# Modulated block with GLU feed-forwards, gated delta-rule branch and windowed attention

A Trainium2 kernel in Tile, and a series of changes to it. Each change is traced through the code, then its result is given.

The kernel runs two gated feed-forward stages around a middle stage that combines a chunked gated delta rule with windowed attention over tokens and context. Most large products split each operand into a high and a low `F32R` part and add three matmuls in PSUM; `Stream` loads and splits weights ahead of their use. The delta-rule part forms `gram` matrices, inverts their diagonal blocks in `base_inverse`, reloads those through the DRAM buffer `rd` in `inverse`, and scans, while `turn` interleaves projection work on TensorE. `attend` then takes one head pair at a time in four steps `b`, with `between` and the gated products filling gaps. Tile derives the waits between conflicting accesses, and the order in which tiles of one tag take their slots, from the accesses in trace order, and `tc.issue_after` adds issue-order edges on one engine.

## The inputs

The reference program's inputs, by name, type and shape:

~~~text
x: float32 [1, 512, 1024]
c: float32 [1, 1024]
ctx: float32 [1, 256, 1024]
c_ctx: float32 [1024]
w_ada: float32 [1, 1024, 9216]
b_ada: float32 [1, 9216]
ln_g: float32 [1, 3, 1024]
ln_b: float32 [1, 3, 1024]
ffn1_w_in: float32 [1, 1024, 5632]
ffn1_w_out: float32 [1, 2816, 1024]
w_in: float32 [1, 1024, 5648]
na_rpb: float32 [1, 8, 15, 31]
gdn_conv_w: float32 [1, 5, 1536]
gdn_a_log: float32 [1, 2, 4]
gdn_dt_bias: float32 [1, 2, 4]
gdn_norm_w: float32 [1, 128]
w_pa: float32 [1, 512, 1024]
w_pb: float32 [1, 512, 1024]
w_o: float32 [1, 1024, 1024]
ffn2_w_in: float32 [1, 1024, 5632]
ffn2_w_out: float32 [1, 2816, 1024]
~~~

## The kernel

This version passes the check below. Parts that the changes do not touch are left out, as marked.

~~~python
from contextlib import nullcontext
import math
from contextlib import ExitStack
import numpy as np
import concourse.bass as bass
import concourse.tile as tile
from concourse import mybir
F32 = mybir.dt.float32
F32R = mybir.dt.float32r
AF = mybir.ActivationFunctionType
ALU = mybir.AluOpType
AX = mybir.AxisListType.X
PSUM = bass.MemoryType.PSUM
DRAM = bass.MemoryType.DRAM
P = 128
D = 1024
KT = D // P
NX = 512
NCT = 256
NF = 22
HF = NF // 2
EPS = 1e-6
ALPHA = 2.0 ** 0.25
NEG = -1.0e30
NA_C0 = (0, 8, 24, 32)
FWD_CH = (0, 1, 2, 3, 4, 5)
BWD_CH = (1, 0, 5, 4, 3, 2)
MSTR = P * P + P
C_MF = 0
C_MB = 128
C_U = 256
C_L = 384
C_SL = 512
C_SF = 640
C_N = 768
SEC = {"qa": 0, "ka": 512, "va": 1024, "q": 1536, "k": 2048, "v": 2560, "z": 3072, "ab": 3584, "ga": 3600, "gb": 4624}
# ... lines 37 to 43 left out
WIN_COLS, WIN_IDX = _win_index()
def body(ctx, tc, I, out, dbg=None):
    nc = tc.nc
    V, S, G, T = nc.vector, nc.scalar, nc.gpsimd, nc.tensor
    dbg = dbg or {}
    def pool(name, side="left", space=None):
        kw = dict(name=name, bufs=1, reuse_waits="tile")
        if space is not None:
            kw["space"] = space
        else:
            kw["side"] = side
        g = tc.tile_pool(**kw)
        st = ExitStack()
        p = st.enter_context(g)
        return p, st.close
    uid = [0]
    def tl(p, shape, tag, bufs=1, dt=F32):
        uid[0] += 1
        return p.tile(list(shape), dt, name=f"{tag}_{uid[0]}", tag=tag, bufs=bufs)
    def tt(e, o, a, b, op):
        e.tensor_tensor(o, a, b, op)
# ... lines 65 to 89 left out
    def ln_stats(sp, src):
# ... lines 91 to 95 left out
        return mv, rsqrt_eps(sp, mv[:, 1:2], 1, eng=V)
    def ln_norm(sp, dst, src, act=False, eng=V):
        mv, rs = ln_stats(sp, src)
        if act:
# ... lines 100 to 102 left out
        else:
            eng.tensor_scalar(dst, src[:], mv[:, 0:1], rs[:, 0:1], op0=ALU.subtract, op1=ALU.mult)
    def split(src, hi, lo, behind=()):
        with tc.issue_after(behind[0]) if behind and behind[0] else nullcontext():
            S.copy(hi, src)
        with tc.issue_after(behind[1]) if behind else nullcontext():
            marks["lo"] = V.tensor_tensor(lo, src, hi.bitcast(F32), ALU.subtract).ins
    def to_u(tp, pp, xn, uh, ul, c0, scale, shift, tag="u32", behind=()):
        u32 = tl(tp, [P, KT, P], tag)
        for hb in range(2):
# ... lines 113 to 123 left out
        def __init__(self, wp, srcs, bufs, ahead):
            self.wp, self.srcs, self.bufs, self.ahead = wp, list(srcs), bufs, ahead
            self.q, self.i, self.extra, self.raw, self.behind = [], 0, {}, None, {}
        def fill(self, n):
            while len(self.q) < n and self.i < len(self.srcs):
                src, p, bufs, rp, rb = self.srcs[self.i], self.wp, self.bufs, self.wp, self.bufs
                if isinstance(src, tuple):
                    if src[1] not in self.extra:
                        return
                    p, bufs, rp, rb = self.extra[src[1]]
                    src = src[0]
                c = src.shape[-1]
                raw = self.raw() if self.raw else tl(rp, [P, D], "wr", rb)
                marks["raw"] = nc.sync.dma_start(raw[:, 0:c], src).ins
                hi = tl(p, [P, D], "wh", bufs, F32R)
                lo = tl(p, [P, D], "wl", bufs, F32R)
                split(raw[:, 0:c], hi[:, 0:c], lo[:, 0:c], self.behind.get(self.i, ()))
                self.q.append((hi, lo))
                self.i += 1
        def get(self, ahead=None):
            self.fill((self.ahead if ahead is None else ahead) + 1)
            return self.q.pop(0)
    def mm3(ps, wh, wl, uh, ul, nk=KT):
        for k in range(nk):
            mm3k(ps, wh, wl, uh, ul, k, nk)
    def mm3k(ps, wh, wl, uh, ul, k, nk=KT):
        a, b = wh[:, k * P:k * P + P], wl[:, k * P:k * P + P]
        T.matmul(ps, a, uh[:, k, :], start=(k == 0), stop=False)
        T.matmul(ps, a, ul[:, k, :], start=False, stop=False)
        marks["mm"] = T.matmul(ps, b, uh[:, k, :], start=False, stop=(k == nk - 1)).ins
    def down(pp, ws, hs, ntt, kl, pre=(), between=None, after=None, pieces=0, post=(), n=None):
        banks = [[tl(pp, [P, 512], "ps", 8) for _ in range(2)] for _ in range(ntt)]
        done = [0] * ntt
        def one(i, t, wh, wl, cols=((0, 0, 512), (1, 0, 512)), first=None, last=None):
            hh, hl = hs[i]
            if first is None:
                first, last = done[t] == 0, done[t] == nk - 1
                done[t] += 1
            sl = slice(t * P, (t + 1) * P)
            for j, (a, b) in enumerate(((hh, wh), (hh, wl), (hl, wh))):
                for d, c0, c1 in cols:
                    T.matmul(banks[t][d][:, c0:c1], a[:, sl], b[:, d * 512 + c0:d * 512 + c1], start=first and j == 0, stop=last and j == 2)
        nk = n or len(hs)
        n = nk - len(pre) - len(post)
        for j, (i, w) in enumerate(list(pre) + [(i, None) for i in range(n - kl)]):
            w = w or ws.get()
            for t in range(ntt):
                one(i, t, *w)
            if between:
                between(j)
        tail = list(post)
        if kl:
            ws.fill(kl)
            tail = [(i, ws.get(0)) for i in range(n - kl, n)] + tail
        if tail:
            for t in range(ntt):
                if pieces and t == ntt - 1:
                    n = 1024 // pieces
                    for c in range(0, 1024, n):
                        for j, (i, w) in enumerate(tail):
                            one(i, t, *w, ((c // 512, c % 512, c % 512 + n),), False, j == len(tail) - 1)
                    continue
                for j, (i, w) in enumerate(tail):
                    one(i, t, *w)
                    if after:
                        after(t, j, banks[t])
        return banks, tail
    def to_row(t, pp, cols, row):
        ps = tl(pp, [8, P], "ps", 8)
        T.transpose(ps[:], cols, ident)
        S.activation(t[:], ps[:], AF.Copy, scale=0.5)
        nc.sync.dma_start(row, t[:])
    def bcast_row(dst, row):
        nc.sync.dma_start(dst[:], row.rearrange("k p -> (k p)")[None].broadcast_to([P, D]))
    def load_ln(p, i):
        g = tl(p, [P, D], "lng")
        b = tl(p, [P, D], "lnb")
        nc.sync.dma_start(g[:], I["ln_g"][i:i + 1, :].broadcast_to([P, D]))
        nc.sync.dma_start(b[:], I["ln_b"][i:i + 1, :].broadcast_to([P, D]))
        return g, b
    def post_ln(sp, t, g, b):
        mv, rs = ln_stats(sp, t)
        V.scalar_tensor_tensor(t[:], t[:], mv[:, 0:1], g[:], op0=ALU.subtract, op1=ALU.mult)
        marks["x2"] = V.scalar_tensor_tensor(t[:], t[:], rs[:, 0:1], b[:], op0=ALU.mult, op1=ALU.add).ins
# ... lines 208 to 214 left out
    def glu(tp, pa, pb, n, hh, hl):
        s = tl(tp, [P, NX], "fs", 2)
        S.activation(s[:, 0:n], pa[:], AF.Silu)
        gated_by[0] = V.tensor_tensor(s[:, 0:n], s[:, 0:n], pb[:], ALU.mult).ins
        split(s[:, 0:n], hh[:, 0:n], hl[:, 0:n])
    def dot_cols(tp, raw, crow, col, c, alone=False):
        pr = raw if alone else tl(tp, [P, D], "adap")
        V.scalar_tensor_tensor(pr[:], raw[:], 1.0, crow, op0=ALU.mult, op1=ALU.mult, accum_out=col[:, c:c + 1])
# ... lines 223 to 245 left out
    def secs(col, s):
        return col[:, s * 8:s * 8 + 8]
    wp, close_wp = pool("w")
    WB = 2
# ... lines 250 to 254 left out
    CX = 384
# ... lines 256 to 269 left out
    def raw1():
        raws[0] += 1
        k = raws[0] % 5
        return tl(tp, [P, D], "wr") if k == 0 else tl(tp, [P, D], "ra", 2) if k > 2 else tl(wp, [P, D], "wr", WB)
    def rows(w, ks):
        return [w[k * P:(k + 1) * P, :] for k in ks]
    def tok_src(kind, t):
        return I["x" if kind == "x" else "ctx"][t * P:(t + 1) * P, :]
# ... lines 278 to 293 left out
    def order1():
        t = lambda fs: [I["up1"][2 * f + j] for f in fs for j in range(2)]
        dn = lambda a, b: rows(I["dn1"], range(a, b))
        o = t(range(F0, N1)) + t(range(N1)) + dn(0, N1) + dn(0, N1 - 2)
        return [(w, "x") if j % 3 == 1 else w for j, w in enumerate(o)]
    def h_x():
        h = tl(hxp, [P, 2, NX], "hx", N1, F32R)
        return h[:, 0], h[:, 1]
    def h_c():
        h = tl(hcp, [P, 2, NCT], "hc", N1, F32R)
        return h[:, 0], h[:, 1]
# ... lines 305 to 307 left out
    PSB = [2]
# ... lines 309 to 332 left out
    def start_mm(i, k):
        (wh, wl), ps, sl = w0[i], acc0[i][:], slice(k * P, (k + 1) * P)
        T.matmul(ps, wh[:, sl], uxh[:, k, :], start=(k == 0), stop=False)
        T.matmul(ps, wh[:, sl], uxl[:, k, :], start=False, stop=False)
        T.matmul(ps, wl[:, sl], uxh[:, k, :], start=False, stop=(k == KT - 1))
# ... lines 338 to 363 left out
    def rows_out(p, tag, bufs):
        while rows_due:
            to_row(tl(p, [P, 512], tag, bufs)[0:8, 0:P], pp, *rows_due.pop(0))
    def ada_step(n=1, behind="lo"):
        marks["dot"] = marks[behind]
        for _ in range(n):
            next(ada, None)
# ... lines 371 to 403 left out
    class Seven:
        def __init__(self, f):
# ... lines 406 to 408 left out
            nc.sync.dma_start(self.rb[:], I["up1"][2 * f + 1])
        def keep(self, src, hi, lo, ns):
            split(src, hi, lo)
            for j, n in enumerate(ns):
                c = slice(512 * j, 512 * j + 512)
                self.w[n] = hi[:, c], lo[:, c]
        def prep_a(self):
            self.keep(self.ra[:], tl(wx, [P, D], "wh", 1, F32R)[:], tl(wx, [P, D], "wl", 1, F32R)[:], (1, 2))
# ... lines 417 to 421 left out
        def prep_3(self):
            s = sraw[0]
            V.tensor_tensor(s[:, D:], self.ra[:, 512:], s[:, 512:D], ALU.subtract)
            self.keep(s[:, D:], tl(tp, [P, 512], "fs", 2, F32R)[:], tl(tp, [P, 512], "fs", 2, F32R)[:], (3,))
        def prep_b(self):
            ra, rb = self.ra, self.rb
            V.tensor_tensor(rb[:, 0:512], ra[:, 0:512], rb[:, 0:512], ALU.subtract)
            self.keep(rb[:], tl(wp, [P, D], "wh", WB, F32R)[:], tl(wp, [P, D], "wl", WB, F32R)[:], (7, 4))
# ... lines 430 to 466 left out
    def load_g(w):
        g[:] = [tl(tp, [P, 512], "fs", 2) for _ in range(2)]
        row = gates[(w, 2)].rearrange("k p -> (k p)")[None]
        for d in range(2):
            nc.sync.dma_start(g[d][:], row[:, d * 512:(d + 1) * 512].broadcast_to([P, 512]))
# ... lines 472 to 490 left out
    NHX = 9
# ... lines 492 to 498 left out
    def raw2():
        raws2[0] += 1
        return tl(tp, [P, D], "wr") if raws2[0] % 2 else tl(sgp, [P, D], "wr")
# ... lines 502 to 528 left out
    def spread(p, src, nm):
        sq = tl(p, [P, D], "sq")
        ss = tl(p, [P, 1], "ss", 4)
        S.activation(sq[:], src[:], AF.Square, bias=nm[:, 0:1], accum_out=ss[:, 0:1])
        return rsqrt_eps(p, ss[:, 0:1], 1, 1.0 / D)
# ... lines 534 to 550 left out
    def u2(p, pp, kind, t, y):
        uh, ul, col = (uxh, uxl, colx) if kind == "x" else (uch, ucl, colc)
        to_u(p, pp, y, uh, ul, t * P, secs(col, 4), secs(col, 3))
    wp2, close_wp2 = pool("w1b")
    NT = 4
# ... lines 556 to 561 left out
    def h_load(t, src):
        nc.sync.dma_start(t[:, 1].bitcast(F32), src)
        split(t[:, 1].bitcast(F32), t[:, 0], t[:, 1])
        return t[:, 0], t[:, 1]
    def h_split(n):
        while len(hx) < min(n, N2):
            hx.append(h_load(tl(hxp, [P, 2, NX], "hx", NHX, F32R), hd[len(hx), :, 0:NX]))
    def h_split_c(n):
        while len(hc) < min(n, N2):
            hc.append(h_load(tl(hcp, [P, 2, NCT], "hc", N2, F32R), hd[len(hc), :, NX:]))
# ... lines 572 to 603 left out
    def between(j):
        if j in FIN1:
            t = FIN1.index(j)
            u2(fc, pp, "x", t, finish1(fc, "x", t, accx[t], nms[t]))
    def after(t, j, banks):
        if j == NT - 1:
            nms.append(evac1(lp, banks, x1c[t], x1c[t], gc))
# ... lines 611 to 615 left out
    FILLS = [(n, 0) for n in ("qa", "ka", "va")] + [(n, m) for m in range(8) for n in ("ga", "gb")]
# ... lines 617 to 638 left out
    def win_w(name, m):
        assert next(names) == (name, m)
        return ws.get()
# ... lines 642 to 647 left out
    def win_c(w):
        pc = tl(pm, [P, NCT], *PMB)
        mm3(pc[:], w[0], w[1], uch, ucl)
        return pc
    def fill_spill(p, name, m, dst, parts=1):
        w = win_w(name, m)
        px = tl(pm, [P, NX], *PMB)
# ... lines 655 to 697 left out
    NR = 3
# ... lines 699 to 761 left out
    def conv(px, pc, j):
        C = tl(ga_, [P, 772], "convc", 2)
        R = convr[cvn[0] % NR]
# ... lines 765 to 773 left out
        return C
    def to_tok(C, lo, n):
        ps = tl(pg, [P, n, P], "pg", 5)
        for t in range(n):
            T.transpose(ps[:, t, :], C[:, lo + t * P:lo + (t + 1) * P], ident)
        return ps
    def l2n(ps, dst, n):
        sq = tl(ga_, [P, 4, P], "sq", 2)
        S.activation(sq[:, 0:n], ps[:], AF.Square)
# ... lines 783 to 785 left out
        V.tensor_tensor(dst, ps[:], rs[:, :, None].to_broadcast([P, n, P]), ALU.mult)
    def rot(kn, dst):
        t1 = tl(ga_, [P, 4, P], "t1")
        t2 = tl(ga_, [P, 4, P], "t2")
# ... lines 790 to 796 left out
    def unit_k(h):
        w = win_w("k", h)
        C = conv(win_x(w), win_c(w), 4 + h)
# ... lines 800 to 812 left out
    def unit_v(h):
        w = win_w("v", h)
        C = conv(win_x(w), win_c(w), 8 + h)
# ... lines 816 to 819 left out
    def unit_q(h):
        C = conv(win_x(win_w("q", h)), None, h)
# ... lines 822 to 831 left out
    def unit_kc(m):
        pc = win_c(win_w("ka", m))
        c = tl(ga_, [P, NCT], "vsc", 2)
        S.copy(c[:], pc[:])
        nc.sync.dma_start(kcd[m], c[:])
        yield
    def unit_vc(m):
        pc = win_c(win_w("va", m))
        c = tl(ga_, [P, NCT], "vsc", 2)
        S.copy(c[:], pc[:])
        yield
        ps = tl(pg, [P, 2, P], "pg", 5)
# ... lines 844 to 849 left out
    for m in range(4):
        for _ in fill_spill(ga_, "z", m, zd):
            pass
        if m > 1:
# ... lines 854 to 858 left out
    next(units[0])
    with tc.issue_after(marks["mm"]):
        T.matmul(tl(pp, [P, 512], "ps", 8)[:, 0:64], uxh[:, 0, 0:P], uxh[:, 0, 0:64], start=True, stop=True)
    u2(fc, pp, "c", 1, ys[1])
    close_fc()
# ... lines 864 to 872 left out
    close_wa()
    ws.ahead = 1
    close_uc()
    close_pg()
    close_pm()
    pm, close_pm = pool("pmb", space=PSUM)
    pgq, close_pgq = pool("pgb", space=PSUM)
    PMB[:] = "pm", 2
    gq, close_gq = pool("gq")
    spool, done = [gq], [0]
    gb_, close_gb = pool("gbase", "right")
    FS, N0, NKQ, NLATE = 4, 2, 2, 3
    RATE = {"g": (2, 3.0, 0.7), "l": (7.2,), "i": (1.5, 0, 0), "s": (0.7, 0.9, 0.5)}
    NBT, NAT, NT6, NTT = 8, 8, 1, 2
    last = [None]
    def mm(*a, **k):
        last[0] = T.matmul(*a, **k).ins
    def mt(*a):
        last[0] = T.transpose(*a).ins
    def fill_steps():
        dst = {"qa": qad, "ka": kad, "va": vad, "ga": gad, "gb": gbd}
        for n, m in FILLS:
            for _ in fill_spill(spool[0], n, m, dst[n], FS):
                done[0] += 1
                yield
    fills, due = fill_steps(), [0.0]
    def turn(kind, i):
        due[0] += RATE[kind][i]
        while due[0] >= 1:
            due[0] -= 1
            with tc.issue_after(last[0]):
                next(fills, None)
    def mats_of(s):
        return [(0, FWD_CH[s], 0), (0, FWD_CH[s], 1), (1, BWD_CH[s], 0), (1, BWD_CH[s], 1)]
    kqd = tl(dp, [2, 2, 2, P, 512], "kqd")[:]
    kk01 = {}
    def products(p, s):
        def one(n, a, o):
            if s == 1:
                return [kk01[p][:, m ^ 2] for m in range(4)]
            if s < 4:
                t = tl(pgq, [P, 4, P], "pq", 2)
                for m, (d, c, i) in enumerate(mats_of(s)):
                    mm(t[:, m, :], kT[2 * p + i][:, c], a[2 * p + i][:, c - o], start=True, stop=True)
                if s == 0:
                    kk01[p] = t
                else:
                    u = tl(gb_, [P, 4, P], "kq", NKQ)
                    S.copy(u[:], t[:])
                    nc.sync.dma_start(kqd[n, s - 2, p], u[:].rearrange("p m c -> p (m c)"))
            else:
                t = tl(gb_, [P, 4, P], "kq", NKQ)
                for h in range(2):
                    nc.sync.dma_start(t[:, 2 * h:2 * h + 2].rearrange("p m c -> p (m c)"), kqd[n, 5 - s, p, :, 256 * (1 - h):256 * (2 - h)])
            return t
        yield one(0, kT, 0)
        for _ in range(1 if s > 1 else 4 * s * p):
            turn("g", s // 2)
        if s >= 2:
            yield one(1, qT, 2)
            turn("g", s // 2)
    def decay_place(s, p):
        if s == 2 or s < 2 and p == 1:
            a = 2 * (s == 2)
            return oaccs[p if s == 2 else s][:, a:a + 2].rearrange("p a b c -> p (a b) c")
        return tl(gb_, [P, 4, P], "Dt", 2)[:]
    def gram(p, s, bd, g):
        mats = mats_of(s)
        Dt = decay_place(s, p)
        nc.sync.dma_start(Dt[:], bass.AP(gcd.tensor, gcd.offset + (4 * s + 2 * p) * P, [[0, P], [24 * P, 2], [1, 2 * P]]))
        for m, (d, c, i) in enumerate(mats):
            msk = cst[:, (C_MF if d == 0 else C_MB):][:, 0:P]
            with tc.issue_after(marks["At" if s > 3 else "Bt"]) if s > 1 else nullcontext():
                V.scalar_tensor_tensor(Dt[:, m], Dt[:, m], gcum[:, d, s, 2 * p + i:2 * p + i + 1], msk, op0=ALU.subtract, op1=ALU.add)
        S.activation(Dt[:], Dt[:], AF.Exp)
        Bt, At = tl(gq, [P, 4, P], "Bt", NBT), None
        for n, t in enumerate(products(p, s)):
            if n == 0:
                for m, (d, c, i) in enumerate(mats):
                    b = V.scalar_tensor_tensor(Bt[:, m], t[m] if s == 1 else t[:, m], beta[:, d, s, 2 * p + i:2 * p + i + 1], Dt[:, m], op0=ALU.mult, op1=ALU.mult)
                if s < 2:
                    marks["Bt"] = b.ins
                nc.sync.dma_start(bass.AP(bd.tensor, bd.offset + g * MSTR, [[P, P], [4 * MSTR, 4], [1, P]]), Bt[:])
            else:
                At = tl(gq, [P, 4, P], "At", NAT)
                a = V.tensor_tensor(At[:], t[:], Dt[:], ALU.mult)
                if s < 4:
                    marks["At"] = a.ins
        return Bt, At
    def base_inverse(bd, rd):
        L = tl(gb_, [P, 32, 32], "L")
        tr = tl(gb_, [64, 32, 32], "Ltr")
        Xt = tl(gb_, [P, 16, 32], "Xt", 2)
        G.memset(Xt[:], 0.0)
        for q in range(4):
            G.memset(Xt[32 * q:32 * q + 32].rearrange("p c k -> p (c k)")[:, q % 2:512:34], 1.0)
        st = 32 * P + 32
        for q in range(4):
            dst = tr[32 * q:32 * q + 32] if q < 2 else L[32 * q:32 * q + 32]
            nc.sync.dma_start(dst, bass.AP(bd.tensor, bd.offset + (q // 2) * 8 * MSTR, [[st, 32], [P, 32], [1, 32]]))
        S.copy(L[0:64].rearrange("p r c -> p c r"), tr[:])
        G.memset(L[:].rearrange("p r c -> p (r c)")[:, 0:1024:33], -1.0)
        for i in range(1, 32):
            c = (i + 1) // 2
            t = tl(gb_, [P, 16, 32], "bt")
            V.tensor_tensor(t[:, 0:c, 0:i + 1], L[:, i:i + 1, 0:i + 1].to_broadcast([P, c, i + 1]), Xt[:, 0:c, 0:i + 1], ALU.mult)
            V.tensor_reduce(Xt[:, 0:c, i], t[:, 0:c, 0:i + 1], AX, ALU.add, negate=True)
            if i % 4 == 0:
                yield
        nc.sync.dma_start(bass.AP(rd.tensor, rd.offset, [[512, P], [1, 512]]), Xt[:].rearrange("p c k -> p (c k)"))
        yield
    T6s = [tl(gq, [P, 8, 64], f"T6{i}") for i in range(NT6)]
    Tts = [tl(gq, [P, 8, P], f"Tt{i}") for i in range(NTT)]
    for t in T6s + Tts:
        G.memset(t[:], 0.0)
    inv_n = [0]
    def inverse(bi, st, rd, Bts):
        T0 = tl(gq, [P, 8, 32], "T0", 2)
        T1 = tl(gq, [P, 8, 32], "T1", 2)
        for dst, d in ((T1, 0), (T0, 1)):
            for q in range(2):
                nc.sync.dma_start(dst[q:P:2, 4 * d:4 * d + 4], bass.AP(rd.tensor, rd.offset + (2 * d + q) * 16384 + st * 2048, [[32, 64], [2 * 2048, 4], [1, 32]]))
        fl = lambda t, m: t[:, m:m + 4].rearrange("p m c -> p (m c)")
        V.transpose(fl(T0, 0), fl(T1, 0))
        V.transpose(fl(T1, 4), fl(T0, 4))
        blk = [slice(32 * b, 32 * b + 32) for b in range(4)]
        T6, Tt = T6s[inv_n[0] % NT6], Tts[inv_n[0] % NTT]
        inv_n[0] += 1
        sysm = lambda b: slice(0, 4) if b % 2 else slice(4, 8)
        bt = lambda k, b: Bts[k % 2][:, k // 2 + (0 if b else 2)]
        for b, r in enumerate(blk):
            o = 32 * (b % 2)
            S.copy(T6[r, :, o:o + 32], T0[r])
            G.tensor_copy(Tt[r, :, 32 * b:32 * b + 32], T1[r])
        py = tl(pgq, [P, 4, 32], "pi", 2)
        for k in range(4):
            for b, r in enumerate(blk):
                q, m = blk[b ^ 1], k if b % 2 else 4 + k
                mm(py[r, k, :], bt(k, b % 2)[q, r], T0[q, m, :], start=True, stop=True, tile_position=(32 * (b ^ 1), 32 * b))
        turn("i", bi)
        Y = tl(gq, [P, 4, 32], "Y2", 2)
        V.tensor_copy(Y[:], py[:])
        p0 = tl(pgq, [P, 4, 32], "pi", 2)
        p1 = tl(pgq, [P, 4, 32], "pi", 2)
        for k in range(4):
            for b, r in enumerate(blk):
                m = k if b % 2 else 4 + k
                mm(p0[r, k, :], T1[r, m, :], Y[r, k, :], start=True, stop=True, tile_position=(32 * b, 32 * b))
        turn("i", bi)
        for k in range(4):
            for b, r in enumerate(blk):
                m = k if b % 2 else 4 + k
                mm(p1[blk[b ^ 1], k, :], Y[r, k, :], T1[r, m, :], start=True, stop=True, tile_position=(32 * b, 32 * (b ^ 1)))
        turn("i", bi)
        for b, r in enumerate(blk):
            o = 32 * ((b + 1) % 2)
# ... lines 1029 to 1033 left out
        for k in range(4):
            for b in range(2):
                m = k if b else 4 + k
                mm(py[hb[b], k, :], bt(k, b)[hb[1 - b], hb[b]], T6[hb[1 - b], m, :], start=True, stop=True, tile_position=(64 * (1 - b), 64 * b))
        turn("i", bi)
        Y6 = tl(gq, [P, 4, 64], "Y6")
        V.tensor_copy(Y6[:], py[:])
        p1 = tl(pgq, [P, 4, 64], "pi", 2)
        for k in range(4):
            for b in range(2):
                m = k if b else 4 + k
                mm(p1[hb[1 - b], k, :], Y6[hb[b], k, :], Tt[hb[b], m, hb[b]], start=True, stop=True, tile_position=(64 * b, 64 * (1 - b)))
        turn("i", bi)
        for b in range(2):
            S.activation(Tt[hb[1 - b], sysm(b), hb[b]], p1[hb[1 - b]], AF.Copy, scale=-1.0)
        return [[Tt[:, 4 * d + 2 * i + p] for d in range(2) for i in range(2)] for p in range(2)]
    def bc4(t, s, p):
        return t[:, :, s, 2 * p:2 * p + 2, None].to_broadcast([P, 2, 2, P])
    def v4(t):
        return t.rearrange("p (d i) c -> p d i c", d=2)
    oaccs = [tl(gq, [P, 4, 2, P], f"oacc{p}") for p in range(2)]
    def scan_step(p, s, Tt, At, Sst):
        cf, cb = FWD_CH[s], BWD_CH[s]
        mats = mats_of(s)
# ... lines 1058 to 1076 left out
        if s < 5:
# ... lines 1078 to 1081 left out
            for m in range(4):
                mm(ps[:, m, :], kt[:, m], vn[:, m], start=True, stop=True)
            turn("s", s // 2)
            Sn = tl(gq, [P, 4, P], f"S{p}", 2)
            if Sst is None:
# ... lines 1087 to 1090 left out
        if s >= 2:
            o1 = tl(pgq, [P, 4, P], "pc", 2)
            for m, (d, c, i) in enumerate(mats):
                mm(o1[:, m, :], qT[2 * p + i][:, c - 2], Sst[:, m], start=True, stop=True)
            turn("s", s // 2)
            ot = tl(gq, [P, 4, P], "otmp")
            V.tensor_tensor(v4(ot[:]), v4(o1[:]), bc4(eg, s, p), ALU.mult)
            o2 = tl(pgq, [P, 4, P], "pc", 2)
            for m in range(4):
                mm(o2[:, m, :], At[:, m], vn[:, m], start=True, stop=True)
            turn("s", s // 2)
            if s < 4:
                V.tensor_tensor(oacc[:, cf - 2], ot[:, 0:2], o2[:, 0:2], ALU.add)
# ... lines 1104 to 1109 left out
    def gdn_out(p):
        oacc = oaccs[p]
        for t2 in range(2):
            o = oacc[:, 2 * t2:2 * t2 + 2].rearrange("p t i c -> p (t i) c")
# ... lines 1114 to 1119 left out
        for i in range(2):
# ... lines 1121 to 1124 left out
            S.activation(o, ps[:].rearrange("p t c -> p (t c)"), AF.Copy, scale=nw[:, 0:1])
            nc.sync.dma_start(obd[2 * p + i], o)
    Sst = [None, None]
    res, rds, inv = {}, {}, {}
    def grams(bi):
        bd = tl(dp, [16 * MSTR], f"bd{bi}")[:]
        rds[bi] = tl(dp, [64, 1024], f"rd{bi}")[:]
        for j in (0, 2, 1, 3) if bi == 0 else range(4):
            res[(bi, j)] = gram(j % 2, 2 * bi + j // 2, bd, 2 * (j % 2) + j // 2)
        return base_inverse(bd, rds[bi])
    def step(gen, n=8):
        for _ in range(n):
            next(gen, None)
    def inv_of(bi, st):
        inv[(bi, 2 * st)], inv[(bi, 2 * st + 1)] = inverse(bi, st, rds[bi], [res[(bi, 2 * st + p)][0] for p in range(2)])
    def scan_of(bi, j):
        p = j % 2
        Sst[p] = scan_step(p, 2 * bi + j // 2, inv[(bi, j)], res[(bi, j)][1], Sst[p])
    for _ in range(N0 * FS):
        next(fills)
    step(grams(0))
    base = grams(1)
    turn("l", 0)
    inv_of(0, 0)
    step(base, 4)
    inv_of(0, 1)
    step(base)
    scan_of(0, 0)
    scan_of(0, 1)
    base = grams(2)
    scan_of(0, 2)
    step(base, 2)
    scan_of(0, 3)
    step(base, 2)
    inv_of(1, 0)
    step(base, 2)
    scan_of(1, 0)
    step(base)
    close_gb()
    ne, close_ne = pool("ne", "right")
    def att_load(p, m):
        qk = []
        for n, c, src in (("qa", NX, qad), ("ka", NX, kad), ("kc", NCT, kcd)):
            hi, lo = tl(p, [P, c], n + "h", 1, F32R), tl(p, [P, c], n, 1, F32R)
            nc.sync.dma_start(lo[:].bitcast(F32), src[m])
            S.copy(hi[:], lo[:].bitcast(F32))
            G.tensor_tensor(lo[:], lo[:].bitcast(F32), hi[:].bitcast(F32), ALU.subtract)
            qk.append((hi[:], lo[:]))
        bias = tl(p, [P, 3, 2, 256], "bias")
        nc.sync.dma_start(bias[:], I["na_bias"][:, :, 2 * m:2 * m + 2, :].rearrange("t p h k -> p t h k"))
        va = tl(p, [P, NX], "va")
        nc.sync.dma_start(va[:], vad[m])
        w = tl(p, [P, 4, 8, 32], "vst")
        pv = va[:].rearrange("p (r c) -> p r c", c=64)
        for b in range(4):
            S.copy(w[:, b], pv[:, :, NA_C0[b]:NA_C0[b] + 32])
        return *qk, bias, w
    ready = att_load(ne, 0)
    scan_of(1, 1)
    inv_of(1, 1)
    inv_of(2, 0)
    scan_of(1, 2)
    scan_of(1, 3)
    inv_of(2, 1)
    for j in range(4):
        scan_of(2, j)
    for p in range(2):
        gdn_out(p)
    if "ob" in dbg:
        nc.sync.dma_start(dbg["ob"].rearrange("p m t -> m p t"), obd)
    while done[0] < (len(FILLS) - NLATE) * FS or done[0] % FS:
        next(fills)
    close_gq()
# ... lines 1198 to 1205 left out
    oal = tl(np_, [P, 4, NX], "oal", 1, F32R)
    obh = tl(np_, [P, 4, NX], "obh", 1, F32R)
    obl = tl(np_, [P, 4, NX], "obl", 1, F32R)
    yb = tl(np_, [P, KT, NX], "yb")
    na_, close_na = pool("na")
    def att_values(w):
        wf = w[:].rearrange("p b r c -> p b (r c)")
        vw = tl(na_, [P, 4, 2, P], "vw", 2)
        for hb in range(2):
            ps = tl(pg, [P, 4, P], "pt", 2)
            for q in range(4):
                b, kt = hb * 2 + q // 2, q % 2
                T.transpose(ps[:, q, :], wf[:, b, kt * P:(kt + 1) * P], ident)
            V.tensor_copy(vw[:, hb * 2:hb * 2 + 2].rearrange("p b k c -> p (b k) c"), ps[:])
        return vw
    def attend(m, qa, ka, kc, bias, w, between):
        vc = tl(na_, [P, 2, P], "vc", 2)
        nc.sync.dma_start(vc[:], vcd[m])
        po = tl(pg, [P, 4, P], "po", 1)
        dg = [tl(na_, [P, NX], "z", 2)[:].rearrange("p (b i c) -> p b i c", b=2, i=2) for _ in range(2)]
        for b in range(4):
            pts = []
            sc = tl(pg, [P, 2, 512], "sc", 2)
            for o, k in ((0, [t.rearrange("p (r c) -> p r c", c=64)[:, :, NA_C0[b]:NA_C0[b] + 32] for t in ka]), (256, kc)):
                for j, (u, v) in enumerate(((0, 0), (0, 1), (1, 0))):
                    for i in range(2):
                        r = slice(i * 64, i * 64 + 64)
                        last = T.matmul(sc[:, i, o:o + 256], qa[u][r, b * P:(b + 1) * P], k[v][r], start=j == 0, stop=j == 2, tile_position=(i * 64, 0))
            between(m, b, last.ins)
            V.tensor_tensor(sc[:, :, 0:256], sc[:, :, 0:256], bias[:, (0, 1, 1, 2)[b]], ALU.add)
            nm = tl(na_, [P, 2], "nm", 4)
            V.tensor_reduce(nm[:], sc[:], AX, ALU.max, negate=True)
            pr = tl(na_, [P, 2, 512], "pr", 2)
            sm = tl(na_, [P, 2], "sm", 4)
            for i in range(2):
                S.activation(pr[:, i], sc[:, i], AF.Exp, bias=nm[:, i:i + 1], accum_out=sm[:, i:i + 1])
            V.reciprocal(sm[:], sm[:])
            for i in range(2):
                G.tensor_scalar(dg[b // 2][:, b % 2, i], ident, sm[:, i:i + 1], None, op0=ALU.mult)
            for i in range(2):
                pt = tl(pg, [P, 4, P], "pt", 2)
                for q in range(4):
                    T.transpose(pt[:, q, :], pr[:, i, q * P:(q + 1) * P], ident)
                pT = tl(na_, [P, 4, P], "pT", 4)
                S.copy(pT[:], pt[:])
                pts.append(pT)
            if b == 0:
                vw = att_values(w)
            for q in range(4):
                for i, pT in enumerate(pts):
                    f = slice(i * 64, i * 64 + 64)
                    vv = vw[:, b, q, f] if q < 2 else vc[:, q - 2, f]
                    T.matmul(po[f, b, :], vv, pT[:, q, :], start=(q == 0), stop=(q == 3), tile_position=(0, i * 64))
        ri = tl(pg, [P, 4, P], "pt", 2)
        for b in range(4):
            for i in range(2):
                T.matmul(ri[i * 64:i * 64 + 64, b, :], ones[:], dg[b // 2][:, b % 2, i], start=True, stop=True, tile_position=(0, i * 64))
        rv = tl(na_, [P, NX], "ob", 2)[:].rearrange("p (b c) -> p b c", b=4)
        S.copy(rv, ri[:])
        oa = tl(na_, [P, NX], "oa", 2)
        rc = lambda t: t.rearrange("p b (r c) -> p r b c", c=16)
        V.tensor_tensor(oa[:].rearrange("p (r b c) -> p r b c", b=4, c=16), rc(po[:]), rc(rv), ALU.mult)
        if "oa" in dbg:
            nc.sync.dma_start(dbg["oa"][:, m], oa[:])
        split(oa[:], oah[:, m], oal[:, m])
    for m in range(4):
        ob = tl(na_, [P, NX], "ob", 2)
        nc.sync.dma_start(ob[:], obd[m])
        z = tl(na_, [P, NX], "z", 2)
        nc.sync.dma_start(z[:], zd[m])
        V.scalar_tensor_tensor(ob[:], z[:], 0.5, ob[:], op0=ALU.mult, op1=ALU.mult)
        split(ob[:], obh[:, m], obl[:, m])
    spool[0] = na_
    def gated(name, gd, m, oh, ol):
        wh, wl = win_w(name, m)
        gt = tl(np_, [P, NX], "gt", 2)
        nc.sync.dma_start(gt[:], gd[m])
        ps = tl(pm, [P, NX], *PMB)
        mm3(ps[:], wh, wl, oh, ol, 4)
        return gt, ps
    pbs = iter(range(8))
    SLOTS = ((1, 0), (1, 1), (1, 3), (2, 1), (2, 3), (3, 0), (3, 2), (3, 3))
    def between(m, b, scores):
        if m == 3:
            wso.fill(b + 1)
        if (m, b) in SLOTS:
            with tc.issue_after(scores):
                j = next(pbs)
                gt, ps = gated("pb", gbd, j, obh, obl)
                V.scalar_tensor_tensor(yb[:, j], gt[:], 1.0, ps[:], op0=ALU.add, op1=ALU.mult)
    for m in range(4):
        if m == 3:
            close_ne()
            close_ux()
            h2a, close_h2a = pool("h2a", "right")
            wb, close_wb = pool("w3", "right")
            wso = Stream(wp, [(w, k) if k else w for w, k in zip(rows(I["w_o"], range(KT)), ("b", "b", "b", "b", "o", "o", "o", ""))], WB, 1)
            wso.extra = {"b": (wb, 4, np_, 2)}
        attend(m, *ready, between)
        if m == 0:
            for _ in fills:
                pass
        if m < 3:
            ready = att_load((na_, ne)[m % 2], m + 1)
    close_na()
    close_pg()
    close_pm()
    pm, close_pm = pool("pmd", space=PSUM)
    PMB[:] = "pm", 4
    NH = 4
    yp, close_yp = pool("yp", "right")
    yh = tl(yp, [P, KT, NX], "yh", 1, F32R)
    yl = tl(yp, [P, KT, NX], "yl", 1, F32R)
    wo, close_wo = pool("wo", "right")
    wso.extra["o"] = (wo, 3, np_, 2)
    for m in range(8):
        wso.fill(min(4 + (m + 1) // 2, 7))
        gt, ps = gated("pa", gad, m, oah, oal)
        V.scalar_tensor_tensor(gt[:], gt[:], 1.0, ps[:], op0=ALU.add, op1=ALU.mult)
        G.tensor_tensor(yb[:, m], yb[:, m], gt[:], ALU.add)
        split(yb[:, m], yh[:, m], yl[:, m])
    close_npj()
    close_pm()
# ... lines 1329 to 1334 left out
    tl(up, [P, 48], "gap2")
    lp, close_lp = pool("l3")
    gx = tl(lp, [P, D], "gx")
    bcast_row(gx, gates[(0, 5)])
    lng, lnb = load_ln(lp, 1)
    def finish2(t, banks):
        x2 = tl(lp, [P, D], "xr", 2)
        nc.gpsimd.dma_start(x2[:], x1d[t])
        for d in range(2):
            sl = slice(d * 512, (d + 1) * 512)
            h = tl(lp, [P, 512], "h1")
            V.tensor_tensor(h[:], banks[d][:], gx[:, sl], ALU.mult)
            V.scalar_tensor_tensor(x2[:, sl], x2[:, sl], ALPHA, h[:], op0=ALU.mult, op1=ALU.add)
        post_ln(lp, x2, lng, lnb)
        if "x2" in dbg:
            nc.sync.dma_start(dbg["x2"][t * P:(t + 1) * P, :], x2[:])
        y = tl(lp, [P, D], "y1", 2)
        ln_norm(lp, y[:], x2, act=True)
        nc.scalar.dma_start(x2d[t], x2[:])
        return y
    u32s = {}
    def u3(t, y):
        u32s[t] = to_u(lp if t < 3 else lp2, pp, y, uxh, uxl, t * P, secs(colx, 7), secs(colx, 6),
                       behind=(None, norms[3]["ve"]) if t == 2 else ())
    def u3_sums():
        lo, hi = slice(0, 4), slice(4, 8)
        us = []
        for t in (2, 3):
            sl = slice((t - 2) * P, (t - 1) * P)
            a, b = tl(lp, [P, D], "y1", 2)[:].rearrange("p (k c) -> p k c", k=KT), u32s[t]
            V.tensor_tensor(a, uxh[:, :, sl].bitcast(F32), uxl[:, :, sl].bitcast(F32), ALU.add)
            for o, i0, i1 in ((a[:, lo], b[:, lo], a[:, lo]), (b[:, lo], b[:, hi], b[:, lo]), (b[:, hi], b[:, hi], a[:, lo]), (a[:, hi], a[:, hi], b[:, hi])):
                V.tensor_tensor(o, i0, i1, ALU.subtract)
            us.append((sl, a, b))
        for sl, a, b in us:
            for src, (h, l) in ((a, t14), (b[:], t32)):
                split(src, h[:, :, sl], l[:, :, sl])
    ys, norms = [], []
    def after(t, j, banks):
# ... lines 1374 to 1378 left out
    JU, FU = 2, (1, 3)
# ... lines 1380 to 1395 left out
    def h2(p, n):
        hs.append((tl(p, [P, NX], "hh", n, F32R), tl(p, [P, NX], "hl", n, F32R)))
        return hs[-1]
# ... lines 1399 to 1416 left out
    def blocks(f):
# ... lines 1418 to 1432 left out
        S_ = lambda j: (sh[:, j], sl[:, j])
        H_ = lambda h, l, j: (h[:, 512 * j:512 * j + 512], l[:, 512 * j:512 * j + 512])
# ... lines 1435 to 1446 left out
    def seven(w):
        sn = tl(tp, [P, 4, 256], "sn", 2)
        def made(i):
            ps = tl(pp, [P, 256], "ps", 8)
            product(w, i, ps)
            return ps[:]
        c11, c12, c21, c22 = [sn[:, j] for j in range(4)]
        p = made(1)
        S.copy(c11, p)
        p2, p5 = made(2), made(5)
        S.copy(c22, p5)
        V.tensor_tensor(c21, c11, made(6), ALU.add)
        V.tensor_tensor(c11, c11, p2, ALU.add)
# ... lines 1460 to 1472 left out
    def plain(f):
        w = []
        for j, (rp, rn, p, n) in enumerate(((wp, "wr", wp, ("wh", "wl")), (sw, "rb", sw, ("bh", "bl")))):
            raw = tl(rp, [P, D], rn, 2)
            nc.sync.dma_start(raw[:], I["up2"][2 * f + j])
            w.append([tl(p, [P, D], x, 2, F32R) for x in n])
            split(raw[:], *[x[:] for x in w[-1]])
        return w
    def eight(w):
# ... lines 1482 to 1487 left out
    take = lambda f: (eight, plain(f)) if (f - NH) % 6 == 5 else (seven, blocks(f))
    ready = [take(NH), take(NH + 1)]
    for f in range(NH, NF):
        do, w = ready.pop(0)
        do(w)
        if f + 2 < NF:
            ready.append(take(f + 2))
    close_sw()
    close_tp()
    close_up2()
    close_up()
    wd, close_wd = pool("w5")
    hd, close_hd = pool("h3")
    lp, close_lp = pool("l4")
    gx = tl(lp, [P, D], "gx")
    lng, lnb = load_ln(lp, 2)
    arow = tl(lp, [P, D], "arow")
    ws = Stream(wp, [(w, "d") if j % 6 > 1 else w for j, w in enumerate(rows(I["dn2"], range(NF)))], WB, 2)
    ws.extra = {"d": (wd, 4, wp, WB)}
    raw = hs[NH:]
    hs[NH:] = []
    def between(j):
        for h in raw[2 * j:2 * j + 2]:
            split(h, *[t[:] for t in h2(hd, 13)])
        if j == 4:
            nc.sync.dma_start(arow[:], sild.broadcast_to([P, D]))
        if 4 < j < 13:
            c = 59 + j
            raw8 = tl(lp, [P, D], "x2", 2)
            with tc.issue_after(marks["raw"]):
                nc.sync.dma_start(raw8[:], I["w_adaT"][c])
            dot_cols(lp, raw8, arow[:], colx, c, True)
        if j == 13:
            V.tensor_tensor(colx[:, 64:72], colx[:, 64:72], bcol[:, 64:72], ALU.add)
            V.tensor_scalar(colx[:, 64:72], colx[:, 64:72], 0.5, None, op0=ALU.mult)
            nc.gpsimd.dma_start(gates[(0, 8)].rearrange("k p -> p k"), colx[:, 64:72])
            nc.gpsimd.dma_start(gx[:], gates[(0, 8)].rearrange("k p -> (k p)")[None].broadcast_to([P, D]))
    PIECES = 2
    banks, _ = down(pp, ws, hs, 4, KL2, between=between, pieces=PIECES, n=NF)
    for t in range(4):
        h = tl(lp, [P, D], "h4", 2)
        n, m = (512, D) if t < 3 else (D // PIECES, 512)
        st = tl(lp, [P, PIECES, 6], "bst", 4)
        x2 = tl(lp, [P, D], "x2", 2)
        nc.sync.dma_start(x2[:], x2d[t])
        for i, c in enumerate(range(0, D, n)):
            sl = slice(c, c + n)
            V.tensor_tensor(h[:, sl], banks[t][c // 512][:, c % 512:c % 512 + n], gx[:, sl], ALU.mult)
            V.scalar_tensor_tensor(h[:, sl], x2[:, sl], ALPHA, h[:, sl], op0=ALU.mult, op1=ALU.add)
            V.bn_stats(st[:, i, :], h[:, sl])
        mv = tl(lp, [P, 2], "bmv", 4)
        V.bn_aggr(mv[:], st[:, 0:D // n])
        rs = rsqrt_eps(lp, mv[:, 1:2], 1, eng=V)
        for c in range(0, D, m):
            sl = slice(c, c + m)
            V.scalar_tensor_tensor(h[:, sl], h[:, sl], mv[:, 0:1], lng[:, sl], op0=ALU.subtract, op1=ALU.mult)
        for c in range(0, D, m):
            sl = slice(c, c + m)
# ... lines 1546 to 1567 left out
def _rope():
# ... lines 1569 to 1573 left out
    C = np.stack([cos, cos], 2).reshape(NX, P)
# ... lines 1575 to 1577 left out
def _mtiles(w):
    K, N = w.shape
    return w.reshape(K // P, P, N // P, P).transpose(2, 1, 0, 3).reshape(N // P, P, K)
# ... lines 1581 to 1624 left out
def kernel(**inputs):
# ... lines 1626 to 1629 left out
    for name, a in layout(inputs).items():
        arrays[f"in_{name}_dram"] = a
        I[name] = nc.dram_tensor(f"in_{name}_dram", a.shape, mybir.dt.from_np(a.dtype), kind="ExternalInput").ap()
    out = nc.dram_tensor("out_0_dram", (NX, D), F32, kind="ExternalOutput").ap()
# ... lines 1634 to 1639 left out
~~~

## The check

Each version is built for the chip and then run in the instruction-level simulator with its race detector on. The run must end, and the outputs must be finite and agree with the reference within bounds. A version can fail by a data race (a PSUM bank conflict among them), a semaphore race, a deadlock, NaN or inf, wrong values, a read of memory that it has not written, or a refusal by the build. The simulator fills memory that was never written with NaN and refuses most reads of bytes that still belong to an earlier tile. Tile gives a tile its slot at its first write; tiles of one tag take their slots in the order in which the code first writes them, while other ready work may be reordered; a deadlock over slots is found when the kernel is built.

## Change 1, to the kernel above

~~~diff
--- before.py
+++ after.py
@@ -1162,12 +1162,13 @@
     step(base)
     close_gb()
     ne, close_ne = pool("ne", "right")
-    def att_load(p, m):
+    def att_load(p, m, behind=(None, None)):
         qk = []
         for n, c, src in (("qa", NX, qad), ("ka", NX, kad), ("kc", NCT, kcd)):
             hi, lo = tl(p, [P, c], n + "h", 1, F32R), tl(p, [P, c], n, 1, F32R)
             nc.sync.dma_start(lo[:].bitcast(F32), src[m])
-            S.copy(hi[:], lo[:].bitcast(F32))
+            with tc.issue_after(behind[0]) if behind[0] else nullcontext():
+                S.copy(hi[:], lo[:].bitcast(F32))
             G.tensor_tensor(lo[:], lo[:].bitcast(F32), hi[:].bitcast(F32), ALU.subtract)
             qk.append((hi[:], lo[:]))
         bias = tl(p, [P, 3, 2, 256], "bias")
@@ -1176,8 +1177,9 @@
         nc.sync.dma_start(va[:], vad[m])
         w = tl(p, [P, 4, 8, 32], "vst")
         pv = va[:].rearrange("p (r c) -> p r c", c=64)
-        for b in range(4):
-            S.copy(w[:, b], pv[:, :, NA_C0[b]:NA_C0[b] + 32])
+        with tc.issue_after(behind[1]) if behind[1] else nullcontext():
+            for b in range(4):
+                S.copy(w[:, b], pv[:, :, NA_C0[b]:NA_C0[b] + 32])
         return *qk, bias, w
     ready = att_load(ne, 0)
     scan_of(1, 1)
@@ -1239,7 +1241,7 @@
             sm = tl(na_, [P, 2], "sm", 4)
             for i in range(2):
                 S.activation(pr[:, i], sc[:, i], AF.Exp, bias=nm[:, i:i + 1], accum_out=sm[:, i:i + 1])
-            V.reciprocal(sm[:], sm[:])
+            marks["rec"] = V.reciprocal(sm[:], sm[:]).ins
             for i in range(2):
                 G.tensor_scalar(dg[b // 2][:, b % 2, i], ident, sm[:, i:i + 1], None, op0=ALU.mult)
             for i in range(2):
@@ -1247,10 +1249,12 @@
                 for q in range(4):
                     T.transpose(pt[:, q, :], pr[:, i, q * P:(q + 1) * P], ident)
                 pT = tl(na_, [P, 4, P], "pT", 4)
-                S.copy(pT[:], pt[:])
+                marks["pT", b] = S.copy(pT[:], pt[:]).ins
                 pts.append(pT)
             if b == 0:
                 vw = att_values(w)
+            if m == 0:
+                ob_part(b)
             for q in range(4):
                 for i, pT in enumerate(pts):
                     f = slice(i * 64, i * 64 + 64)
@@ -1268,13 +1272,17 @@
         if "oa" in dbg:
             nc.sync.dma_start(dbg["oa"][:, m], oa[:])
         split(oa[:], oah[:, m], oal[:, m])
-    for m in range(4):
-        ob = tl(na_, [P, NX], "ob", 2)
-        nc.sync.dma_start(ob[:], obd[m])
-        z = tl(na_, [P, NX], "z", 2)
-        nc.sync.dma_start(z[:], zd[m])
-        V.scalar_tensor_tensor(ob[:], z[:], 0.5, ob[:], op0=ALU.mult, op1=ALU.mult)
-        split(ob[:], obh[:, m], obl[:, m])
+    def ob_load(m):
+        nc.sync.dma_start(yb[:, m], obd[m])
+        nc.sync.dma_start(yb[:, 4 + m], zd[m])
+    def ob_part(b):
+        for m in (2 * b - 2, 2 * b - 1):
+            if 0 <= m < 4:
+                split(yb[:, m], obh[:, m], obl[:, m], (marks["pT", b], marks["rec"]))
+        for m in (2 * b, 2 * b + 1):
+            if m < 4:
+                with tc.issue_after(marks["rec"]):
+                    V.scalar_tensor_tensor(yb[:, m], yb[:, 4 + m], 0.5, yb[:, m], op0=ALU.mult, op1=ALU.mult)
     spool[0] = na_
     def gated(name, gd, m, oh, ol):
         wh, wl = win_w(name, m)
@@ -1286,6 +1294,8 @@
     pbs = iter(range(8))
     SLOTS = ((1, 0), (1, 1), (1, 3), (2, 1), (2, 3), (3, 0), (3, 2), (3, 3))
     def between(m, b, scores):
+        if m == 0:
+            ob_load(b)
         if m == 3:
             wso.fill(b + 1)
         if (m, b) in SLOTS:
@@ -1306,7 +1316,7 @@
             for _ in fills:
                 pass
         if m < 3:
-            ready = att_load((na_, ne)[m % 2], m + 1)
+            ready = att_load((na_, ne)[m % 2], m + 1, (marks["pT", 1] if m == 0 else None, marks["pT", 2 - m] if m < 2 else None))
     close_na()
     close_pg()
     close_pm()
~~~

The change loads `obd` and `zd` into `yb` during the first `attend`, spreads the `ob` products and splits over its first three steps in `ob_part`, and adds `issue_after` edges to `att_load`. Two things are to be checked: whether every `yb[:, m]` and `yb[:, 4 + m]` is loaded by `ob_load` before `ob_part` multiplies it, and whether `gated` results enter `yb` only after the splits have read it.

In step `b` of `attend`, `between(m, b, last.ins)` is traced before `ob_part(b)`. For `m == 0` it calls `ob_load(b)`, which writes only `yb[:, b]` and `yb[:, 4 + b]`. `ob_part(b)` multiplies `for m in (2 * b, 2 * b + 1)`. In step 0 that covers m = 0 and m = 1, but only `yb[:, 0]` and `yb[:, 4]` have a load. The product for m = 1 reads `yb[:, 1]` and `yb[:, 5]`, whose load is traced in step 1. Tile orders that load behind the earlier read, so the product meets bytes `yb` never wrote, left from whatever used the space before.

The splits are traced in step 1 (m = 0, 1) and step 2 (m = 2, 3). The first `gated` result enters `yb` at entry (1, 0) of `SLOTS`, in the next `attend`, so that order holds. A second fault exists: `ob_load(1)` overwrites the m = 1 product, and its split takes raw `obd` data. The unwritten read in step 0 comes before it.

Verdict: it reads memory that it has not written, or goes out of bounds.

Result: the version read memory that it had not written, or went out of bounds.

~~~text
RuntimeError: Attempt to read data for sbuf tensor yb_1758_9566 (id: 1352) accessed memory that's potentially conflicting with
  - qT_978_5227 (line 62, 
~~~

## Change 2, to the kernel above

~~~diff
--- before.py
+++ after.py
@@ -882,7 +882,7 @@
     spool, done = [gq], [0]
     gb_, close_gb = pool("gbase", "right")
     FS, N0, NKQ, NLATE = 4, 2, 2, 3
-    RATE = {"g": (2, 3.0, 0.7), "l": (7.2,), "i": (1.5, 0, 0), "s": (0.7, 0.9, 0.5)}
+    RATE = {"g": (2, 3.9, 0.7), "i": (1.5, 0, 0), "s": (0.7, 0.9, 0.5)}
     NBT, NAT, NT6, NTT = 8, 8, 1, 2
     last = [None]
     def mm(*a, **k):
@@ -926,38 +926,27 @@
                     nc.sync.dma_start(t[:, 2 * h:2 * h + 2].rearrange("p m c -> p (m c)"), kqd[n, 5 - s, p, :, 256 * (1 - h):256 * (2 - h)])
             return t
         yield one(0, kT, 0)
-        for _ in range(1 if s > 1 else 4 * s * p):
-            turn("g", s // 2)
+        turn("g", s // 2)
         if s >= 2:
             yield one(1, qT, 2)
             turn("g", s // 2)
-    def decay_place(s, p):
-        if s == 2 or s < 2 and p == 1:
-            a = 2 * (s == 2)
-            return oaccs[p if s == 2 else s][:, a:a + 2].rearrange("p a b c -> p (a b) c")
-        return tl(gb_, [P, 4, P], "Dt", 2)[:]
     def gram(p, s, bd, g):
         mats = mats_of(s)
-        Dt = decay_place(s, p)
+        Dt = tl(gb_, [P, 4, P], "Dt", 2)
         nc.sync.dma_start(Dt[:], bass.AP(gcd.tensor, gcd.offset + (4 * s + 2 * p) * P, [[0, P], [24 * P, 2], [1, 2 * P]]))
         for m, (d, c, i) in enumerate(mats):
             msk = cst[:, (C_MF if d == 0 else C_MB):][:, 0:P]
-            with tc.issue_after(marks["At" if s > 3 else "Bt"]) if s > 1 else nullcontext():
-                V.scalar_tensor_tensor(Dt[:, m], Dt[:, m], gcum[:, d, s, 2 * p + i:2 * p + i + 1], msk, op0=ALU.subtract, op1=ALU.add)
+            V.scalar_tensor_tensor(Dt[:, m], Dt[:, m], gcum[:, d, s, 2 * p + i:2 * p + i + 1], msk, op0=ALU.subtract, op1=ALU.add)
         S.activation(Dt[:], Dt[:], AF.Exp)
         Bt, At = tl(gq, [P, 4, P], "Bt", NBT), None
         for n, t in enumerate(products(p, s)):
             if n == 0:
                 for m, (d, c, i) in enumerate(mats):
-                    b = V.scalar_tensor_tensor(Bt[:, m], t[m] if s == 1 else t[:, m], beta[:, d, s, 2 * p + i:2 * p + i + 1], Dt[:, m], op0=ALU.mult, op1=ALU.mult)
-                if s < 2:
-                    marks["Bt"] = b.ins
+                    V.scalar_tensor_tensor(Bt[:, m], t[m] if s == 1 else t[:, m], beta[:, d, s, 2 * p + i:2 * p + i + 1], Dt[:, m], op0=ALU.mult, op1=ALU.mult)
                 nc.sync.dma_start(bass.AP(bd.tensor, bd.offset + g * MSTR, [[P, P], [4 * MSTR, 4], [1, P]]), Bt[:])
             else:
                 At = tl(gq, [P, 4, P], "At", NAT)
-                a = V.tensor_tensor(At[:], t[:], Dt[:], ALU.mult)
-                if s < 4:
-                    marks["At"] = a.ins
+                V.tensor_tensor(At[:], t[:], Dt[:], ALU.mult)
         return Bt, At
     def base_inverse(bd, rd):
         L = tl(gb_, [P, 32, 32], "L")
@@ -979,7 +968,9 @@
             V.tensor_reduce(Xt[:, 0:c, i], t[:, 0:c, 0:i + 1], AX, ALU.add, negate=True)
             if i % 4 == 0:
                 yield
-        nc.sync.dma_start(bass.AP(rd.tensor, rd.offset, [[512, P], [1, 512]]), Xt[:].rearrange("p c k -> p (c k)"))
+        for q in range(4):
+            nc.sync.dma_start(bass.AP(rd.tensor, rd.offset + (q // 2) * 32 * 1024 + (q % 2) * 32, [[1024, 32], [64, 16], [1, 32]]),
+                              Xt[32 * q:32 * q + 32])
         yield
     T6s = [tl(gq, [P, 8, 64], f"T6{i}") for i in range(NT6)]
     Tts = [tl(gq, [P, 8, P], f"Tt{i}") for i in range(NTT)]
@@ -990,8 +981,7 @@
         T0 = tl(gq, [P, 8, 32], "T0", 2)
         T1 = tl(gq, [P, 8, 32], "T1", 2)
         for dst, d in ((T1, 0), (T0, 1)):
-            for q in range(2):
-                nc.sync.dma_start(dst[q:P:2, 4 * d:4 * d + 4], bass.AP(rd.tensor, rd.offset + (2 * d + q) * 16384 + st * 2048, [[32, 64], [2 * 2048, 4], [1, 32]]))
+            nc.sync.dma_start(dst[:, 4 * d:4 * d + 4], bass.AP(rd.tensor, rd.offset + (st + 8 * d) * 4096, [[32, P], [2 * 4096, 4], [1, 32]]))
         fl = lambda t, m: t[:, m:m + 4].rearrange("p m c -> p (m c)")
         V.transpose(fl(T0, 0), fl(T1, 0))
         V.transpose(fl(T1, 4), fl(T0, 4))
@@ -1144,7 +1134,6 @@
         next(fills)
     step(grams(0))
     base = grams(1)
-    turn("l", 0)
     inv_of(0, 0)
     step(base, 4)
     inv_of(0, 1)
@@ -1519,9 +1508,8 @@
             dot_cols(lp, raw8, arow[:], colx, c, True)
         if j == 13:
             V.tensor_tensor(colx[:, 64:72], colx[:, 64:72], bcol[:, 64:72], ALU.add)
-            V.tensor_scalar(colx[:, 64:72], colx[:, 64:72], 0.5, None, op0=ALU.mult)
-            nc.gpsimd.dma_start(gates[(0, 8)].rearrange("k p -> p k"), colx[:, 64:72])
-            nc.gpsimd.dma_start(gx[:], gates[(0, 8)].rearrange("k p -> (k p)")[None].broadcast_to([P, D]))
+            to_row(tl(lp, [8, P], "row8"), pp, colx[:, 64:72], gates[(0, 8)])
+            bcast_row(gx, gates[(0, 8)])
     PIECES = 2
     banks, _ = down(pp, ws, hs, 4, KL2, between=between, pieces=PIECES, n=NF)
     for t in range(4):
~~~

The change alters the `rd` layout, gives every gram a `Dt` tile from `gb_`, drops several ordering edges and turns, and produces the last gate row through `to_row` and `bcast_row`. Two things are to be checked: whether the `rd` reads in `inverse` address what `base_inverse` now writes, and whether `to_row` can get a `ps` slot in `pp` while `down` holds its `banks`.

`base_inverse` stores group q, row r, column group c at (q // 2) * 32768 + r * 1024 + c * 64 + (q % 2) * 32. In units of 32 words that is 1024 * (q // 2) + 32 * r + x, with x = 2 * c + q % 2. `inverse` reads unit 128 * (st + 8 * d) + p + 256 * k, so d = q // 2, r = 4 * st + 8 * k + p // 32 and x = p % 32. The layouts agree.

`down` makes 4 × 2 = 8 `banks` of tag `ps` with 8 slots, and its step j = 0 writes all eight. At `j == 13`, `to_row` needs a ninth `ps` tile for its transpose. A bank is released only after the final loop multiplies it by `gx[:, sl]`. `gx` comes from `bcast_row`, which reads `gates[(0, 8)]`, which `to_row` stores from that ninth tile. Slot waits for `gx`, and `gx` waits for the slot: a circle. Behind it, the `x2` tiles of t = 0 and 1 keep both their slots, so t = 2 gets none.

Verdict: it deadlocks.

Result: the version deadlocked.

~~~text
DeadlockException: Deadlock detected!
Tile x2_2653_14945 (needed by I-14946, InstDMACopy from kernel.py::1520) is waiting for a slot of tag 'x2' of pool 'l4' (bufs=2); all of that tag's slots are held by x2_2641_14907, x2_2647_14926.
Tile ps_2620_14672 (needed by I-14673, InstMatmult from kernel.py::193) is waiting for a slot of tag 'ps' of pool 'pp3' (bufs=8); all of that tag's slots are held by ps_2519_14133, ps_2520_14134, ps_2521_14135, ps_2522_14136, ps_2523_14137, ps_2524_14138, ps_2525_14139, ps_2526_14140.
If the tiles on a line above must be live at the same time, raise bufs= for their tag or give some of them another tag.
  line 1622, in kernel: with tile.TileContext(nc, schedule_with_timeline_sim=True) as tc:
~~~

## Change 3, to the kernel above

~~~diff
--- before.py
+++ after.py
@@ -1162,12 +1162,13 @@
     step(base)
     close_gb()
     ne, close_ne = pool("ne", "right")
-    def att_load(p, m):
+    def att_load(p, m, behind=(None, None)):
         qk = []
         for n, c, src in (("qa", NX, qad), ("ka", NX, kad), ("kc", NCT, kcd)):
             hi, lo = tl(p, [P, c], n + "h", 1, F32R), tl(p, [P, c], n, 1, F32R)
             nc.sync.dma_start(lo[:].bitcast(F32), src[m])
-            S.copy(hi[:], lo[:].bitcast(F32))
+            with tc.issue_after(behind[0]) if behind[0] else nullcontext():
+                S.copy(hi[:], lo[:].bitcast(F32))
             G.tensor_tensor(lo[:], lo[:].bitcast(F32), hi[:].bitcast(F32), ALU.subtract)
             qk.append((hi[:], lo[:]))
         bias = tl(p, [P, 3, 2, 256], "bias")
@@ -1176,8 +1177,9 @@
         nc.sync.dma_start(va[:], vad[m])
         w = tl(p, [P, 4, 8, 32], "vst")
         pv = va[:].rearrange("p (r c) -> p r c", c=64)
-        for b in range(4):
-            S.copy(w[:, b], pv[:, :, NA_C0[b]:NA_C0[b] + 32])
+        with tc.issue_after(behind[1]) if behind[1] else nullcontext():
+            for b in range(4):
+                S.copy(w[:, b], pv[:, :, NA_C0[b]:NA_C0[b] + 32])
         return *qk, bias, w
     ready = att_load(ne, 0)
     scan_of(1, 1)
@@ -1239,7 +1241,7 @@
             sm = tl(na_, [P, 2], "sm", 4)
             for i in range(2):
                 S.activation(pr[:, i], sc[:, i], AF.Exp, bias=nm[:, i:i + 1], accum_out=sm[:, i:i + 1])
-            V.reciprocal(sm[:], sm[:])
+            marks["rec"] = V.reciprocal(sm[:], sm[:]).ins
             for i in range(2):
                 G.tensor_scalar(dg[b // 2][:, b % 2, i], ident, sm[:, i:i + 1], None, op0=ALU.mult)
             for i in range(2):
@@ -1247,10 +1249,12 @@
                 for q in range(4):
                     T.transpose(pt[:, q, :], pr[:, i, q * P:(q + 1) * P], ident)
                 pT = tl(na_, [P, 4, P], "pT", 4)
-                S.copy(pT[:], pt[:])
+                marks["pT", b] = S.copy(pT[:], pt[:]).ins
                 pts.append(pT)
             if b == 0:
                 vw = att_values(w)
+            if m == 0:
+                ob_part(b)
             for q in range(4):
                 for i, pT in enumerate(pts):
                     f = slice(i * 64, i * 64 + 64)
@@ -1268,13 +1272,17 @@
         if "oa" in dbg:
             nc.sync.dma_start(dbg["oa"][:, m], oa[:])
         split(oa[:], oah[:, m], oal[:, m])
-    for m in range(4):
-        ob = tl(na_, [P, NX], "ob", 2)
-        nc.sync.dma_start(ob[:], obd[m])
-        z = tl(na_, [P, NX], "z", 2)
-        nc.sync.dma_start(z[:], zd[m])
-        V.scalar_tensor_tensor(ob[:], z[:], 0.5, ob[:], op0=ALU.mult, op1=ALU.mult)
-        split(ob[:], obh[:, m], obl[:, m])
+    def ob_load(m):
+        nc.sync.dma_start(yb[:, m], obd[m])
+        nc.sync.dma_start(yb[:, 4 + m], zd[m])
+    def ob_part(b):
+        for m in (2 * b - 4, 2 * b - 3):
+            if 0 <= m < 4:
+                split(yb[:, m], obh[:, m], obl[:, m], (marks["pT", 2], marks["rec"]))
+        for m in (2 * b - 2, 2 * b - 1):
+            if 0 <= m < 4:
+                with tc.issue_after(marks["rec"]):
+                    V.scalar_tensor_tensor(yb[:, m], yb[:, 4 + m], 0.5, yb[:, m], op0=ALU.mult, op1=ALU.mult)
     spool[0] = na_
     def gated(name, gd, m, oh, ol):
         wh, wl = win_w(name, m)
@@ -1286,6 +1294,9 @@
     pbs = iter(range(8))
     SLOTS = ((1, 0), (1, 1), (1, 3), (2, 1), (2, 3), (3, 0), (3, 2), (3, 3))
     def between(m, b, scores):
+        if m == 0 and b < 2:
+            ob_load(2 * b)
+            ob_load(2 * b + 1)
         if m == 3:
             wso.fill(b + 1)
         if (m, b) in SLOTS:
@@ -1306,7 +1317,7 @@
             for _ in fills:
                 pass
         if m < 3:
-            ready = att_load((na_, ne)[m % 2], m + 1)
+            ready = att_load((na_, ne)[m % 2], m + 1, (marks["pT", 1] if m == 0 else None, marks["pT", 2 - m] if m < 2 else None))
     close_na()
     close_pg()
     close_pm()
~~~

The change loads `obd` and `zd` into `yb` in the first two steps of the first `attend`, does the products and splits in later steps through `ob_part`, and adds `issue_after` edges to `att_load`. Two things are to be checked: whether each `yb` slice is loaded before its product and multiplied before its split, and whether every `marks` entry used names an instruction already traced, leaving no cycle.

`between` is traced before `ob_part` in each step. Step 0 loads m = 0 and 1, and step 1 loads m = 2 and 3, each into `yb[:, m]` and `yb[:, 4 + m]`; the highest index is 7 of `KT` = 8. Products follow `for m in (2 * b - 2, 2 * b - 1)`: m = 0, 1 in step 1 and m = 2, 3 in step 2. Splits follow `for m in (2 * b - 4, 2 * b - 3)`: m = 0, 1 in step 2 and m = 2, 3 in step 3. Every slice is therefore loaded, multiplied and split in that trace order, and Tile turns the overlaps into waits. The first `gated` write to `yb` is at (1, 0), after all four splits.

`marks["pT", 2]` is set by the `S.copy` of step 2 before `ob_part(2)` runs, and `marks["rec"]` is set in every step before it. `att_load` takes `("pT", 1)` and `("pT", 2)` after `attend` has returned. Each edge thus points to an instruction traced earlier on the same engine, so these edges form no cycle.

Verdict: it passes the check.

Result: the version passed the check.

## Change 4, on top of change 3

~~~diff
--- before.py
+++ after.py
@@ -1294,9 +1294,8 @@
     pbs = iter(range(8))
     SLOTS = ((1, 0), (1, 1), (1, 3), (2, 1), (2, 3), (3, 0), (3, 2), (3, 3))
     def between(m, b, scores):
-        if m == 0 and b < 2:
-            ob_load(2 * b)
-            ob_load(2 * b + 1)
+        if m == 0:
+            ob_load(b)
         if m == 3:
             wso.fill(b + 1)
         if (m, b) in SLOTS:
~~~

The change makes `between` call `ob_load(b)` once in each of the four steps of the first `attend`, instead of two loads in each of the first two steps. Two things are to be checked: whether `yb[:, m]` and `yb[:, 4 + m]` are loaded before `ob_part` multiplies them for every `m`, and whether each `split` into `obh` and `obl` reads the product rather than raw `obd` data.

In the version it starts from, `ob_part(b)` multiplies `for m in (2 * b - 2, 2 * b - 1)`, that is m = 0, 1 in step 1 and m = 2, 3 in step 2. `between` runs before `ob_part` in a step and now loads one m per step: 0, 1, 2, 3. By the products of step 1, m = 0 and 1 are loaded. By those of step 2, m = 2 is loaded, but `yb[:, 3]` and `yb[:, 7]` get their `nc.sync.dma_start` in step 3. The m = 3 product of step 2 therefore reads two slices that nothing has written through `yb`. Tile keeps the later load behind this read, so the bytes met are those of earlier users of the space.

Splits run in step 2 for m = 0, 1 and in step 3 for m = 2, 3. For m = 0 to 2 the load precedes the product. For m = 3, `ob_load(3)` overwrites the product just before the split, which then takes raw `obd` data. That second fault lies one step after the unwritten read.

Verdict: it reads memory that it has not written, or goes out of bounds.

Result: the version read memory that it had not written, or went out of bounds.

~~~text
RuntimeError: Attempt to read data for sbuf tensor yb_1758_9566 (id: 1352) accessed memory that's potentially conflicting with
  - qT_977_5226 (line 62, 
~~~
